# A change to a kernel

A Trainium2 kernel in raw Bass. Each change is traced through the code before it is run; then its result is given, and at the end why.

## The inputs

From the reference program:

~~~python
D_MODEL = 1024
BATCH = 1
SEQ = 256
DEPTH = 1
HEAD_DIM = 64
A_Q_HEADS = D_MODEL // HEAD_DIM
A_KV_HEADS = A_Q_HEADS // 4
A_HALF_WINDOW = 128
B_GROUPS = ((128, 1), (512, 4), (2048, 16))
B_HEADS_PER_GROUP = 4
B_N_HEADS = B_HEADS_PER_GROUP * len(B_GROUPS)
TOTAL_BIAS_HEADS = A_Q_HEADS + B_N_HEADS
N_BUCKETS = 32
MAX_DISTANCE = 1024
N_EXPERTS = 32
TOP_K = 4
D_FF = D_MODEL
SWIGLU_LIMIT = 7.0
SWIGLU_ALPHA = 1.702
EPS = 1e-5
NEG_INF = -1e30
A_Q_W = A_Q_HEADS * HEAD_DIM
A_KV_W = A_KV_HEADS * HEAD_DIM
B_QKV_W = B_N_HEADS * HEAD_DIM
B_OUT_W = B_HEADS_PER_GROUP * HEAD_DIM
IN_WIDTHS = (A_Q_W, A_KV_W, A_KV_W, B_QKV_W, B_QKV_W, B_QKV_W, D_MODEL, D_MODEL)
IN_WIDTH = sum(IN_WIDTHS)
kernel_name = "hybrid_gated_window_dilated_attn_moe"
_drawn_inputs = setup_inputs
def setup_inputs(seed: int = 0) -> dict:
    key = jax.random.key(seed)
    ks = jax.random.split(key, 20)
    nrm = jax.random.normal
    f32 = jnp.float32
    Ly = DEPTH
    return {
        "x": nrm(ks[0], (BATCH, SEQ, D_MODEL), f32),
        "norm_mix": 1.0 + 0.02 * nrm(ks[1], (Ly, D_MODEL), f32),
        "w_in": nrm(ks[2], (Ly, D_MODEL, IN_WIDTH), f32) * D_MODEL ** -0.5,
        "b_in": 0.02 * nrm(ks[3], (Ly, IN_WIDTH), f32),
        "sinks": 0.5 * nrm(ks[4], (Ly, A_Q_HEADS), f32),
        "rel_bias": 0.2 * nrm(ks[5], (N_BUCKETS, TOTAL_BIAS_HEADS), f32),
        "w_branch_a": nrm(ks[6], (Ly, A_Q_W, D_MODEL), f32) * A_Q_W ** -0.5,
        "w_branch_b": nrm(ks[7], (Ly, B_OUT_W, D_MODEL), f32) * B_OUT_W ** -0.5,
        "w_out": nrm(ks[8], (Ly, D_MODEL, D_MODEL), f32) * D_MODEL ** -0.5,
        "norm_ffn": 1.0 + 0.02 * nrm(ks[9], (Ly, D_MODEL), f32),
        "router_w": nrm(ks[10], (Ly, D_MODEL, N_EXPERTS), f32) * D_MODEL ** -0.5,
        "router_b": 0.01 * nrm(ks[11], (Ly, N_EXPERTS), f32),
        "w_gate": nrm(ks[12], (Ly, N_EXPERTS, D_MODEL, D_FF), f32) * D_MODEL ** -0.5,
        "b_gate": 0.01 * nrm(ks[13], (Ly, N_EXPERTS, D_FF), f32),
        "w_up": nrm(ks[14], (Ly, N_EXPERTS, D_MODEL, D_FF), f32) * D_MODEL ** -0.5,
        "b_up": 0.01 * nrm(ks[15], (Ly, N_EXPERTS, D_FF), f32),
        "w_down": nrm(ks[16], (Ly, N_EXPERTS, D_FF, D_MODEL), f32) * D_FF ** -0.5,
        "b_down": 0.01 * nrm(ks[17], (Ly, N_EXPERTS, D_MODEL), f32),
        "norm_final": 1.0 + 0.02 * nrm(ks[18], (D_MODEL,), f32),
    }
def setup_inputs(seed=0):
    import zlib
    import numpy as np
    out = dict(_drawn_inputs(seed))
    spreads = {}
    factors = {'sinks': 64.0,
     'b_gate': 25.131,
     'b_up': 36.86,
     'b_down': 24.117,
     'norm_final': 24.43,
     'norm_mix': 2.826,
     'router_b': 4.802}
    for name, (base, spread) in spreads.items():
        noise = np.random.default_rng([zlib.crc32(name.encode()), seed]).standard_normal(out[name].shape)
        drawn = base * np.exp(spread * noise) if base else spread * noise
        out[name] = __import__('jax').numpy.asarray(drawn.astype(out[name].dtype))
    for name, factor in factors.items():
        out[name] = (out[name] * factor).astype(out[name].dtype)
    return out
~~~

## The kernel

This version passes the check below. Parts that the changes do not touch are left out, as marked.

~~~python
from contextlib import ExitStack
import numpy as np
import concourse.bass as bass
from concourse import mybir
F32 = mybir.dt.float32
F32R = mybir.dt.float32r
I32 = mybir.dt.int32
ALU = mybir.AluOpType
ACT = mybir.ActivationFunctionType
AX = mybir.AxisListType
P = 128
BANK = 512
S, D = 256, 1024
TT = S // P
KC = D // P
DH = 64
QA, KVA = 16, 4
HB, NG = 4, 3
DILATION = (1, 4, 16)
B_HALF = 64
# ... lines 21 to 26 stand in the diff
FAR = 1000.0
LIMIT, ALPHA, EPS, NEG = 7.0, 1.702, 1e-5, -1e30
SCALE = DH ** -0.5
T_QA, T_KA, T_VA, T_QB, T_KB, T_VB, T_GA, T_GB, T_END = np.cumsum(
    [0, QA * DH, KVA * DH, KVA * DH, HB * NG * DH, HB * NG * DH, HB * NG * DH, D, D]) // P
IN_WIDTH = int(T_END) * P
SLOT = 2 * D
PIECE = SLOT // KC
_QA, _KA, _VA, _QB, _KB, _VB, _GA, _GB, _WB = (int(t) * P // PIECE for t in (
    T_QA, T_KA, T_VA, T_QB, T_KB, T_VB, T_GA, T_GB, T_END))
ORDER = [*range(_QB, _GA), *range(_KA, _QB), *range(_QA, _KA), *range(_GA, _WB)]
Q_B, K_B, V_B, K_A, V_A, Q_A, GATE_A, GATE_B, W_B = *(ORDER.index(p) for p in (_QB, _KB, _VB, _KA, _VA, _QA, _GA, _GB)), _WB
W_A = W_B + 1
W_OUT = W_A + D // PIECE
N_PIECES = W_OUT + D // PIECE
RAW, SPLIT = 3, 3
# ... lines 43 to 53 left out
MATRICES = [(e, j) for e in range(E - 2) for j in range(3)] + [
# ... lines 55 to 60 left out
def t5_buckets(rel):
    half = BUCKETS // 2
# ... lines 63 to 66 left out
def constants():
# ... lines 68 to 73 left out
    onehot = (t5_buckets(rel)[None, :] == np.arange(BUCKETS)[:, None]).astype(np.float32)
    mask = np.zeros((NU, 2 * S), np.float32)
    mask[:QA, np.abs(rel) > A_HALF] = NEG
    for g, d in enumerate(DILATION):
        mask[QA + g * HB:QA + (g + 1) * HB, (rel % d != 0) | (np.abs(rel) > B_HALF * d)] = NEG
    return {"square": square, "onehot": onehot, "mask": mask}
def build(nc, io, out, scratch):
    def chunk(k):
        return slice(k * P, (k + 1) * P)
# ... lines 83 to 88 left out
    def of_chunks(o, half):
        return o.rearrange("p (i c) -> p i c", c=KC)[:, :, half * HALF:(half + 1) * HALF]
    B_PAIRS = 2 * NG
    N_PAIRS = B_PAIRS + QA // 2
    FIRST_SLOT = K_A
# ... lines 94 to 99 stand in the diff
        return NG * (j + 1) if j < 2 else B_PAIRS + j - 1
    def mixed_chunk(j):
        return KC + j if j < 2 else j - 2
    N_GATE = W_B - GATE_A
    ctx = ExitStack()
    def sem(name):
        return ctx.enter_context(nc.semaphore(name))
    def area(at):
        here = [at]
# ... lines 109 to 113 left out
    with ctx:
        psum = ctx.enter_context(nc.psum_tensor("psum", [P, 8 * BANK], F32))
        def bank(i, n=1):
            return psum[:, i * BANK:(i + n) * BANK]
# ... lines 118 to 131 left out
        qbT = place("qbT", [P, HB * NG // 2, S])
        kbT = place("kbT", [P, HB * NG // 2, S])
        vb = place("vb", [P, TT, HB * NG * DH])
        qaT = place("qaT", [P, QA // 2, S])
        kaT = place("kaT", [P, KVA, S])
        va = place("va", [P, TT, KVA * DH])
# ... lines 138 to 140 left out
        windows = place("windows", [P, 2, 2, 3 * P])
        PROBS = 4
        probs = place("probs", [P, PROBS, 2, 2, S])
        probsT = place("probsT", [P, 2, 2, TT, S])
        zeros = probsT[:, 0, 0, 0, 0:P]
# ... lines 146 to 151 left out
        columns = place("columns", [P, int(T_END) + KC])
# ... lines 153 to 166 left out
        total = place("total", [P, NG, 4])
# ... lines 168 to 176 left out
        router_bias = place("router_bias", [P, E])
        gain_ffn = place("gain_ffn", [P, KC])
        hidden_ahead = place("hidden_ahead", [P, KC, CAP])
        eps = place("eps", [P, 1])
        once = place("once", [P, 1])
# ... lines 182 to 190 stand in the diff
        mixA_lo = place("mixA_lo", [P, KC, S], F32R)
        here[0] += D * 4
        at_gu_rows = here[0]
        gu_rows = place("gu_rows", [2 * E, D])
        here[0] += D * 4
# ... lines 196 to 229 left out
        squares = [nc.alloc_sbuf_tensor_at(f"squares{i}", [P, D], F32, offset=at) for i, at in enumerate((at_down_bias, at_xT))]
# ... lines 231 to 241 left out
        ident_in, square_in, rows_in, table_in, gu_rows_in, sinks_in = (sem(n) for n in (
            "ident_in", "square_in", "rows_in", "table_in", "gu_rows_in", "sinks_in"))
# ... lines 244 to 253 left out
        h_done, columns_up, columns_done, table_up, table_done = (sem(n) for n in (
            "h_done", "columns_up", "columns_done", "table_up", "table_done"))
# ... lines 256 to 258 left out
        window_in = [sem(f"window_in{i}") for i in range(2)]
# ... lines 260 to 263 left out
        turned_up, turned_copied, weighed = (sem(n) for n in ("turned_up", "turned_copied", "weighed"))
        gates_done, mix_hi_done, mix_lo_done, branch_b_up, branch_b_done = (sem(n) for n in (
            "gates_done", "mix_hi_done", "mix_lo_done", "branch_b_up", "branch_b_done"))
# ... lines 267 to 292 left out
        def is_value(p):
            return V_B <= p < K_A or p == V_A
# ... lines 295 to 300 left out
        def by_parts(m):
            e, kind = MATRICES[m]
            return e in BY_PARTS and kind < 2
# ... lines 304 to 307 left out
        def released(m, part):
            kind = MATRICES[m][1]
            of_expert = 2 * part + 2 if kind < 2 else part + 1
            if m < TAIL:
                return m // 3 * LOADS + (0 if kind < 2 else 2 * PARTS) + of_expert
            return TAIL // 3 * LOADS + (0, 0, 2 * PARTS, 2 * PARTS, 4 * PARTS, 5 * PARTS)[m - TAIL] + of_expert
        PROJ, SCORE, TURN, PV = (0, 1), (2, 3), (4, 5), (6, 7)
        BRANCH_B, BRANCH_A = (2, 3, 1, 0), (2, 3)
        GU_BIAS, COLUMNS, TABLE = 4, 6, 7
        FIRST_BANKS = ((0, 6), (1, 7))
        def proj_out(p, k):
            if p < len(FIRST_BANKS):
                return bank(FIRST_BANKS[p][k])[:, 0:S]
            return bank(PROJ[p % 2])[:, k * S:(k + 1) * S]
        TABLE_PIECE = 2
# ... lines 323 to 333 stand in the diff
                if p >= RAW:
                    sp.wait_ge(*split(p - RAW))
                dst = raw[:, raw_place(p), :]
                if p < W_B:
                    src = io["w_in"][0].rearrange("(c p) n -> p c n", p=P)[:, :, ORDER[p] * PIECE:(ORDER[p] + 1) * PIECE]
                elif p == W_B:
                    src = io["w_branch_b"][0].rearrange("(c p) n -> p c n", p=P)
                elif p < W_OUT:
                    n0 = (p - W_A) * PIECE
                    src = io["w_branch_a"][0].rearrange("(c p) n -> p c n", p=P)[:, :, n0:n0 + PIECE]
                else:
                    src = io["w_out"][0].rearrange("(q c p) n -> q p c n", c=2, p=P)[p - W_OUT]
                sp.dma_start(dst.rearrange("p (c n) -> p c n", c=src.shape[1]), src).then_inc(raw_in[p % RAW], 16)
            for tt in range(TT):
                sp.dma_start(x_sb[:, tt, :], io["x"][0, tt * P:(tt + 1) * P, :]).then_inc(x_in[tt], 16)
            for half in range(2):
                r = slice(half * KC // 2, (half + 1) * KC // 2)
                sp.dma_start(raw[:, raw_place(0), :].rearrange("p (c n) -> p c n", c=KC)[:, r, :],
                             io["w_in"][0].rearrange("(c p) n -> p c n", p=P)[:, r, ORDER[0] * PIECE:(ORDER[0] + 1) * PIECE]
                             ).then_inc(first_in[half], 16)
            load_piece(1)
            sp.dma_start(square[:, 1:, :], io["square"].rearrange("p (k n) -> p k n", k=4)[:, 1:, :]).then_inc(square_in, 16)
# ... lines 356 to 362 stand in the diff
                [P, KVA * DH])).then_inc(sinks_in, 16)
            sp.dma_start(value_bias[:, KVA * DH:], io["b_in"][:, int(T_VB) * P:int(T_GA) * P].to_broadcast(
                [P, HB * NG * DH])).then_inc(sinks_in, 16)
            weights_of = [io[name][0].rearrange("e (p c) n -> e p c n", c=KC) for name in ("w_gate", "w_up", "w_down")]
            def load(m, c0, c1, signal):
                e, kind = MATRICES[m]
                sp.dma_start(ring[m % RING][:, c0:c1, :].rearrange("p c n -> p (c n)"),
                             weights_of[kind][e][:, c0:c1, :].rearrange("p c n -> p (c n)")).then_inc(signal, 16)
            def load_half(m, part):
                load(m, part * HALF, (part + 1) * HALF, place_in[m % RING])
            def load_rest(before, first):
                def free(m, part):
                    sp.wait_ge(used, before + released(m - RING, part))
                steps = 0
                for c0, c1 in zip(OPENING, OPENING[1:]):
                    if c1 % HALF and first:
                        steps += 1
                        sp.wait_ge(first_used, steps)
# ... lines 381 to 403 left out
                for m in range(3 * RING, TAIL):
# ... lines 405 to 407 left out
                    elif MATRICES[m][1] == 0:
# ... lines 409 to 440 left out
            sp.wait_ge(piece_up, W_B)
            load_half(0, 1)
            load_piece(N_PIECES - 4)
            sp.wait_ge(weighed, N_PAIRS)
# ... lines 445 to 447 left out
            sp.wait_ge(piece_up, W_OUT)
            load_half(3, 1)
            sp.wait_ge(sum_done, W_OUT - W_A)
            load_half(1, 0)
            sp.wait_ge(*split(N_PIECES - 2))
            load_half(4, 0)
            sp.wait_ge(piece_up, W_OUT + 2)
            load_split_place(N_PIECES - 3)
            sp.wait_ge(piece_up, W_OUT + 3)
            load_split_place(N_PIECES - 2)
            sp.wait_ge(x2_up, 2 * TT)
            load_split_place(N_PIECES - 1)
            sp.wait_ge(*split(N_PIECES - 1))
            sp.wait_ge(h2_left, TT)
            sp.wait_ge(h2_right, TT)
            load_half(4, 1)
            sp.wait_ge(sumsq_done, TT + 1)
            sp.dma_start(down_bias[:, :], io["b_down"][0]).then_inc(down_bias_in, 16)
            load_rest(0, True)
            sp.wait_ge(passes_done, 1)
            n = sp.value_load(further[0:1, 0:1], min_val=0, max_val=PASSES - 1)
            with sp.If(n > 0):
                with sp.Fori(1, n + 1) as p:
                    for m in range(RING):
                        last = max(range(m, len(MATRICES), RING))
                        sp.wait_ge(used, p * PASS_LOADS + (released(last, PARTS - 1) - PASS_LOADS))
# ... lines 474 to 476 left out
            sp.wait_ge(used, n * PASS_LOADS + (PASS_LOADS - LOADS))
            sp.dma_start(gain_final, io["norm_final"].unsqueeze(0).to_broadcast([P, D])).then_inc(gain_in, 16)
            for tt in range(TT):
                for half in range(2):
                    cols = slice(half * BANK, (half + 1) * BANK)
                    sp.wait_ge(result_done, 2 * tt + half + 1)
                    sp.dma_start(out[0, tt * P:(tt + 1) * P, cols], result[:, tt, cols]).then_inc(y_out, 16)
            sp.wait_ge(y_out, 2 * 16 * TT)
        @block.gpsimd
        def _(pool):
            for half in range(2):
                r = slice(half * SLOT // 2, (half + 1) * SLOT // 2)
                pool.wait_ge(first_hi, half + 1)
                nc.gpsimd.tensor_tensor(piece_lo[:, 0, r], raw[:, raw_place(0), r], piece_hi[:, 0, r].bitcast(F32),
                                        ALU.subtract).then_inc(first_lo, 1)
            pool.wait_ge(table_out, 16)
# ... lines 493 to 500 stand in the diff
            def root_of_sum(at, later=0):
                squared[0] += 1
                act.wait_ge(sumsq_done, squared[0] + later * TT)
                nc.scalar.activation(stats[:, at:at + 1], stats[:, at:at + 1], ACT.Sqrt, bias=eps[:, :],
                                     scale=1.0 / D).then_inc(root_done, 1)
            def split_hi(p):
# ... lines 507 to 511 left out
                nc.scalar.copy(piece_hi[:, p % SPLIT, :], raw[:, raw_place(p), :]).then_inc(hi_done, 1)
            def load_table(i, function):
                nc.scalar.activation(unused[:, i:i + 1], one[:, :], function)
            act.dma_start(ident, io["square"][:, 0:P]).then_inc(ident_in, 16)
            bias_rows = io["b_in"][0].rearrange("(t n) -> t n", n=P)
            for r in (slice(0, 32), slice(32, int(T_END))):
                act.dma_start(rows[r, :], bias_rows[r, :]).then_inc(rows_in, 16)
            act.dma_start(rows[int(T_END):, :], io["norm_mix"][0].rearrange("(t n) -> t n", n=P)).then_inc(rows_in, 16)
# ... lines 520 to 527 left out
            for c in range(KC):
# ... lines 529 to 531 left out
                nc.scalar.activation(hT_hi[:, c, :], bank(2 + c // 2)[:, (c % 2) * S:(c % 2 + 1) * S], ACT.Copy,
                                     scale=columns[:, g:g + 1]).then_inc(hT_hi_done, 1)
            for p in range(1, SPLIT):
                split_hi(p)
            def copy_piece(p):
                act.wait_ge(piece_up, p + 1)
                for k in range(2):
                    src = proj_out(p, k)
                    t = 2 * ORDER[p] + k
                    if p == K_A:
                        g = 2 * (t - int(T_KA))
                        for half in range(2):
                            r = slice(half * DH, (half + 1) * DH)
# ... lines 545 to 554 stand in the diff
            def exps(w):
                act.wait_ge(logits_done, w + 1)
# ... lines 557 to 563 stand in the diff
                    v = more[:, w - NG + 1:w + 1, :]
                    last = nc.scalar.activation(v, v, ACT.Exp)
                elif w >= B_PAIRS:
                    v = more[:, w, :]
                    last = nc.scalar.activation(v, v, ACT.Exp)
                last.then_inc(exps_done, 1)
            def copy_turned(w):
                if w >= 2:
# ... lines 572 to 582 stand in the diff
                v = gates[:, i].rearrange("p f s -> p (f s)")
                nc.scalar.activation(v, v, ACT.Sigmoid).then_inc(gates_done, 1)
            for p in range(W_B + 1):
                slot_no = p - FIRST_SLOT
                if p == TABLE_PIECE + 2:
                    act.wait_ge(table_done, 1)
                    act.dma_start(scratch, table).then_inc(table_out, 16)
# ... lines 590 to 599 left out
                if slot_no + 2 == N_PAIRS - 1:
                    act.wait_ge(scores_up, N_PAIRS)
                    for j, name in enumerate(("b_gate", "b_up")):
                        act.dma_start(gu_rows[j * E:(j + 1) * E, :], io[name][0]).then_inc(gu_rows_in, 16)
                    act.dma_start(router_bias[:, :], io["router_b"].to_broadcast([P, E])).then_inc(moe_in, 16)
                    act.dma_start(gain_ffn[:, :], io["norm_ffn"][0].rearrange("(p c) -> p c", c=KC)).then_inc(moe_in, 16)
# ... lines 606 to 613 left out
            act.dma_start(router[:, :, :], io["router_w"][0].rearrange("(p c) e -> p c e", c=KC)).then_inc(moe_in, 16)
            act.wait_ge(gu_bias_up, 1)
            nc.scalar.copy(gu_bias[:, :, :, :].rearrange("p e c j -> p (c j) e"),
                           bank(GU_BIAS).rearrange("p (k e) -> p k e", e=E)).then_inc(gu_bias_done, 1)
            split_hi(W_B + SPLIT)
            for m in range(W_OUT - W_A):
                act.wait_ge(sum_done, m + 1)
                nc.scalar.copy(mergedT_hi[:, 2 * m:2 * m + 2, :].rearrange("p c s -> p (c s)"),
# ... lines 622 to 625 left out
            for tt in range(TT):
# ... lines 627 to 631 left out
                nc.scalar.copy(h2T[tt][:, 0:KC // 2, :], bank(2 * tt).rearrange("p (c s) -> p c s", s=P)).then_inc(h2T_left, 1)
                root_of_sum(8 + tt)
            for tt in range(TT):
                act.wait_ge(shift_done, tt + 1)
                nc.scalar.activation(weights[:, tt, :], logits[:, tt, :], ACT.Exp,
                                     bias=few[:, tt:tt + 1]).then_inc(exp_done, 1)
            def copy_gathered(pair, to=xT):
                for k in range(KC):
# ... lines 640 to 643 left out
                    at = k % (KC // 2) * 2 * CAP
                    last = nc.scalar.activation(to[:, k, :], bank(DOWN if k < KC // 2 else GATHER)[:, at:at + 2 * CAP],
# ... lines 646 to 652 left out
            with act.Fori(0, n_passes) as p:
# ... lines 654 to 658 left out
                def copy_left(it):
                    act.wait_ge(gu_half, it + 1)
                    nc.scalar.copy(gu[:, 0:BANK].rearrange("p (c i) -> p i c", c=HALF), every(bank(GU))).then_inc(gu_left, 1)
                def sigmoids(it):
                    for half in range(2):
                        f = slice(half * KC // 2, (half + 1) * KC // 2)
                        act.wait_ge(gate_done, 2 * it + half + 1)
                        nc.scalar.activation(sig[:, f, :], gate_c[:, f, :], ACT.Sigmoid, scale=ALPHA).then_inc(sig_done, 1)
                def expert(pair, odd, gathered=None, to=xT):
# ... lines 668 to 674 left out
                    nc.scalar.copy(y_half[:, :], bank(DOWN)).then_inc(y_copied, 1)
# ... lines 676 to 691 left out
                nc.scalar.copy(y_half[:, :], bank(DOWN)).then_inc(y_copied, 1)
# ... lines 693 to 702 left out
        def _(pe):
            mm, tr = nc.tensor.matmul, nc.tensor.transpose
            def mm3(o, a_hi, a_lo, b_hi, b_lo, first, last, **more):
                mm(o, a_hi, b_hi, start=first, stop=False, **more)
                mm(o, a_hi, b_lo, start=False, stop=False, **more)
                return mm(o, a_lo, b_hi, start=False, stop=last, **more)
            pe.wait_ge(zeros_done, 1)
            for _ in range(WARM):
                mm(bank(TABLE)[:, 0:P], zeros, zeros, start=True, stop=True)
# ... lines 712 to 723 left out
            def project(p):
# ... lines 725 to 733 left out
                hi = piece_hi[:, p % SPLIT, :].rearrange("p (c n) -> p c n", c=KC)
                lo = piece_lo[:, p % SPLIT, :].rearrange("p (c n) -> p c n", c=KC)
                values = is_value(p)
                if p < len(FIRST_BANKS):
                    def term(w, x, first, last, w_done=None, x_done=None):
                        for c in range(KC):
# ... lines 740 to 743 left out
                            for k in range(2):
                                done = mm(proj_out(p, k), w[:, c, k * P:(k + 1) * P], x[:, c, :],
                                          start=first and c == 0, stop=last and c == KC - 1)
                        return done
                    if p == 0:
                        term(hi, hT_hi, True, False, first_hi, hT_hi_done)
                        term(hi, hT_lo, False, False, None, hT_lo_done)
                        term(lo, hT_hi, False, True, first_lo).then_inc(piece_up, 1)
                    else:
                        pe.wait_ge(hi_done, 1)
                        term(hi, hT_hi, True, False)
                        term(hi, hT_lo, False, False)
                        pe.wait_ge(*split(1))
                        term(lo, hT_hi, False, True).then_inc(piece_up, 1)
                    return
                for k in range(2):
                    o = bank(PROJ[p % 2])[:, k * S:(k + 1) * S]
# ... lines 761 to 766 stand in the diff
                last.then_inc(piece_up, 1)
            def scores(w):
                t = tile_of(w)
                if w == 0:
                    pe.wait_ge(qkv_copied, V_B)
                if w == B_PAIRS:
                    pe.wait_ge(keys_done, 1)
                if w >= B_PAIRS:
                    done = Q_A + (w - B_PAIRS) // 2 + 1
                    pe.wait_ge(qkv_copied, done - n_values(done))
                if w >= 1:
                    pe.wait_ge(logits_done, w)
                for iq in range(2):
# ... lines 780 to 786 stand in the diff
                pe.wait_ge(norm_done, w + 1)
# ... lines 788 to 794 stand in the diff
                    last.then_inc(turned_up, 1)
            def weigh(w):
                pe.wait_ge(turned_copied, 2 * w + 2)
                pe.wait_ge(values_copied, n_values(K_A) if w < B_PAIRS else n_values(GATE_A))
                j = w // NG if w < B_PAIRS else w - B_PAIRS + 2
                if j >= 2:
                    pe.wait_ge(mix_lo_done, j - 1)
                first, final = (w % NG == 0, w % NG == NG - 1) if w < B_PAIRS else (True, True)
                for jt in range(TT):
                    for i in range(2):
                        if w < B_PAIRS:
                            col = (w % NG * HB + w // NG * 2 + i) * DH
                            values = vb[:, jt, col:col + DH]
# ... lines 808 to 814 stand in the diff
            for p in range(1, W_B):
                project(p)
                if p == TABLE_PIECE:
                    pe.wait_ge(table_in, 48)
                    pe.wait_ge(qkv_copied, len(FIRST_BANKS))
                    mm(bank(TABLE)[0:NU, :], rel_sb, onehot, start=True, stop=True).then_inc(table_up, 1)
# ... lines 821 to 831 left out
            hi, lo = parts(W_B, 2)
            pe.wait_ge(mix_lo_done, 2)
            def branch_b(k):
                if k >= 2:
                    pe.wait_ge(gate_copied, N_GATE)
                for f in (2 * k, 2 * k + 1):
                    for c in range(2):
                        o = bank(BRANCH_B[k])[:, f % 2 * S:(f % 2 + 1) * S]
                        r = slice(f * P, (f + 1) * P)
                        last = mm3(o, hi[:, c, r], lo[:, c, r], mixB_hi[:, c, :], mixB_lo[:, c, :], c == 0, c == 1)
# ... lines 842 to 849 left out
            for m in range(W_OUT - W_A):
                hi, lo = parts(W_A + m, KC)
# ... lines 852 to 855 left out
                for k in range(2):
                    r = slice(k * P, (k + 1) * P)
                    for c in range(KC):
                        if m == 0 and k == 0:
                            pe.wait_ge(mix_lo_done, 2 + c + 1)
                        last = mm3(bank(BRANCH_A[m % 2])[:, k * S:(k + 1) * S], hi[:, c, r], lo[:, c, r],
                                   mixA_hi[:, c, :], mixA_lo[:, c, :], c == 0, c == KC - 1)
                last.then_inc(piece_up, 1)
                if m == 0:
                    pe.wait_ge(gu_rows_in, 32)
                    pe.wait_ge(turned_copied, 2 * N_PAIRS)
# ... lines 867 to 869 left out
            def turn_tokens(tt):
                pe.wait_ge(h2_left, tt + 1)
                pe.wait_ge(h2_right, tt + 1)
                for c in range(KC):
                    last = tr(bank(2 * tt + c // 4)[:, (c % 4) * P:(c % 4 + 1) * P], h2[:, tt, chunk(c)], ident)
                    if c % 4 == 3:
                        last.then_inc(h2T_up, 1)
            def route(tt, within=None):
                for c in range(KC):
# ... lines 879 to 882 left out
                    last = mm(bank(LOGITS[tt])[:, 0:E], h2T[tt][:, c, :], router[:, c, :], start=c == 0, stop=c == KC - 1)
                last.then_inc(logits_up, 1)
            pe.wait_ge(gu_bias_done, 1)
            for m in range(N_PIECES - W_OUT):
                hi, lo = parts(W_OUT + m, 2)
                pe.wait_ge(merged_lo_done, m + 1)
                for tt in range(TT):
                    for k in range(2):
# ... lines 891 to 893 left out
                        r = slice(tt * P, (tt + 1) * P)
                        for nb in range(2):
                            cols = slice(nb * BANK, (nb + 1) * BANK)
                            last = mm3(bank(Y + 2 * tt + nb), mergedT_hi[:, c, r], mergedT_lo[:, c, r],
                                       hi[:, k, cols], lo[:, k, cols], c == 0, False, skip_group_check=True)
# ... lines 899 to 906 left out
            def gather_first(tt, half):
                for c in range(half * KC // 2, (half + 1) * KC // 2):
                    at = c % (KC // 2) * 2 * CAP
# ... lines 910 to 912 left out
            def rank_first():
                pe.wait_ge(chosen_done, 1)
                mm(bank(RANKS[0])[:, 0:E], tri, chosen[:, 0, :], start=True, stop=True).then_inc(rank_up, 1)
# ... lines 916 to 928 left out
            mm(bank(RANKS[1])[:, 0:E], tri, at_edge[:, 1, :], start=False, stop=True).then_inc(rank_up, 1)
            pe.wait_ge(chosen_done, 2)
            mm(bank(COUNT)[:, 0:E], ones, chosen[:, 0, :], start=True, stop=False)
            mm(bank(COUNT)[:, 0:E], ones, chosen[:, 1, :], start=False, stop=True).then_inc(count_up, 1)
# ... lines 933 to 1021 left out
            def step(p, e, m0, first=False, bias=False):
                it = p * E + e
                odd = m0 // 3 % 2
                pair = p * PAIRS + (e - odd) // 2
                gathers = pair + 1 if odd else None
                if e >= 2 * LATE - 2:
                    gathers = pair + 1 + odd if e < 2 * LATE else None
                gate_up(p, it, odd, pair, m0, it, gathers, first,
                        xT_late if e // 2 == LATE else xT)
                turn_gate_up(it, 0)
                if first:
                    return_tokens(1, 0)
                else:
                    y_taken(it)
                    add_to_tokens(0)
                turn_gate_up(it, 1)
                if first:
                    return_tokens(1, 1)
                else:
                    add_to_tokens(1)
                if bias:
                    add_down_bias(p)
                if first:
                    pe.wait_ge(weightT_done, p + 1)
                def before_chunk(k):
                    if k == 0 and gathers is not None:
                        pe.wait_ge(xT_half, gathers + 1)
                    if k == KC - 2:
                        if gathers is not None:
                            pe.wait_ge(xT_done, gathers + 1)
                        turn_spread(it)
                down = arrived(p, m0 + 2)
                for h in range(PARTS):
                    pe.wait_ge(hidden_done, 2 * it + 2 * h // PARTS + 1)
                    down_part(bank(DOWN), h, down, hidden, before_chunk)
# ... lines 1057 to 1093 left out
            with pe.Fori(0, n_passes) as p:
                for e in range(HEAD):
                    step(p, e, 3 * e, first=e == 0)
                for e in range(HEAD, E - 2):
                    step(p, e, 3 * e, bias=e == BIAS_EXPERT)
# ... lines 1099 to 1104 left out
        def _(dve):
            v = nc.vector
            done = [0]
            def step(ins):
                done[0] += 1
                ins.then_inc(vec, 1)
                dve.wait_ge(vec, done[0])
            def inverse_rms(at, n):
                dve.wait_ge(root_done, n)
                step(v.reciprocal(stats[:, at:at + 1], stats[:, at:at + 1]))
            def split_lo(p):
# ... lines 1116 to 1118 left out
                v.tensor_tensor(piece_lo[:, p % SPLIT, :], raw[:, raw_place(p), :],
                                piece_hi[:, p % SPLIT, :].bitcast(F32), ALU.subtract).then_inc(lo_done, 1)
# ... lines 1121 to 1128 left out
            for t0, t1, scale in ((T_QA, T_KA, SCALE), (T_KA, T_QB, 1.0), (T_QB, T_KB, SCALE), (T_KB, T_END + KC, 1.0)):
                r = slice(int(t0), int(t1))
                last = v.tensor_scalar(columns[:, r], bank(COLUMNS)[:, r], scale, None, ALU.mult)
            last.then_inc(columns_done, 1)
            for half in range(2):
                r = slice(half * SLOT // 2, (half + 1) * SLOT // 2)
                dve.wait_ge(first_in[half], 16)
                v.tensor_copy(piece_hi[:, 0, r], raw[:, raw_place(0), r]).then_inc(first_hi, 1)
            for c in range(KC):
                dve.wait_ge(hT_hi_done, 2 * (c // 2) + 2)
                g = int(T_END) + c
                v.scalar_tensor_tensor(hT_lo[:, c, :], bank(2 + c // 2)[:, (c % 2) * S:(c % 2 + 1) * S],
                                       columns[:, g:g + 1], hT_hi[:, c, :].bitcast(F32), ALU.mult,
                                       ALU.subtract).then_inc(hT_lo_done, 1)
            def copy_gates(p):
                dve.wait_ge(piece_up, p + 1)
                for k in range(2):
                    t = 2 * ORDER[p] + k
                    f = t - int(T_GA)
                    last = v.tensor_scalar(gates[:, f // KC, f % KC, :], bank(PROJ[p % 2])[:, k * S:(k + 1) * S],
                                           columns[:, t:t + 1], None, ALU.add)
                last.then_inc(gate_copied, 1)
            def logits_of(w):
                if w >= PROBS:
                    dve.wait_ge(turned_up, 2 * (w - PROBS) + 2)
                dve.wait_ge(window_in[w % 2], 16 * (w // 2 + 1))
                dve.wait_ge(scores_up, w + 1)
                head = heads_of(w)
                for i in range(2):
# ... lines 1158 to 1165 stand in the diff
                    sk = sinks[:, head:head + 2].unsqueeze(2).to_broadcast([P, 2, 2])
                    v.tensor_tensor(more[:, w, :].rearrange("p (i q) -> p i q", i=2), sk,
                                    minus_peak[:, w, :].rearrange("p (i q) -> p i q", i=2), ALU.add).then_inc(logits_done, 1)
                elif w % NG == NG - 1:
                    step(last)
                    own = slice(w - NG + 1, w + 1)
                    step(v.tensor_reduce(both[:, 0, :], minus_peak[:, own, :].rearrange("p g c -> p c g"), AX.X, ALU.min))
                    v.tensor_tensor(more[:, own, :], both[:, 0:1, :].to_broadcast([P, NG, 4]), minus_peak[:, own, :],
                                    ALU.subtract).then_inc(logits_done, 1)
                else:
                    last.then_inc(logits_done, 1)
            def normalise(w):
                if w < B_PAIRS:
                    if w % NG == 0:
                        own = slice(w, w + NG)
                        dve.wait_ge(exps_done, w + NG)
                        step(v.tensor_tensor(total[:, :, :], den[:, own, :], more[:, own, :], ALU.mult))
                        step(v.tensor_reduce(both[:, 1, :], total[:, :, :].rearrange("p g c -> p c g"), AX.X, ALU.add))
                        step(v.reciprocal(both[:, 1, :], both[:, 1, :]))
                        step(v.tensor_tensor(ratio[:, own, :], more[:, own, :], both[:, 1:2, :].to_broadcast([P, NG, 4]),
                                             ALU.mult))
                else:
                    dve.wait_ge(exps_done, w + 1)
                    step(v.tensor_tensor(den[:, w, :], den[:, w, :], more[:, w, :], ALU.add))
                    step(v.reciprocal(ratio[:, w, :], den[:, w, :]))
# ... lines 1191 to 1203 stand in the diff
                split_lo(p)
            def copy_values(p):
                dve.wait_ge(sinks_in, 48)
                dve.wait_ge(piece_up, p + 1)
                r0 = 0 if p == V_A else (1 + p - V_B) * PIECE
                dst = va[:, :, :] if p == V_A else vb[:, :, (p - V_B) * PIECE:(p - V_B + 1) * PIECE]
                v.tensor_tensor(dst, bank(PROJ[p % 2]).rearrange("p (k s) -> p k s", k=2),
                                value_bias[:, r0:r0 + PIECE].unsqueeze(1).to_broadcast([P, TT, PIECE]),
                                ALU.add).then_inc(values_copied, 1)
            for p in range(1, W_B + 1):
# ... lines 1214 to 1220 stand in the diff
                if is_value(p - 1):
                    copy_values(p - 1)
                if p - 1 >= GATE_A:
                    copy_gates(p - 1)
                if 0 <= slot_no + 2 < N_PAIRS:
# ... lines 1226 to 1231 left out
                if p - 1 == K_A:
                    dve.wait_ge(qkv_copied, K_A + 1 - n_values(K_A + 1))
                    v.tensor_copy(kaT[DH:P, 0::2, :], kaT[0:DH, 0::2, :])
                    v.tensor_copy(kaT[0:DH, 1::2, :], kaT[DH:P, 1::2, :]).then_inc(keys_done, 1)
# ... lines 1236 to 1248 left out
            for m in range(W_OUT - W_A):
# ... lines 1250 to 1256 left out
                v.tensor_tensor(products[:, m % 2, :], products[:, m % 2, :], g[:, 1, :], ALU.add).then_inc(sum_done, 1)
                dve.wait_ge(sum_done, m + 1)
                dve.wait_ge(merged_hi_done, m + 1)
                v.tensor_tensor(mergedT_lo[:, 2 * m:2 * m + 2, :].rearrange("p c s -> p (c s)"), products[:, m % 2, :],
                                mergedT_hi[:, 2 * m:2 * m + 2, :].bitcast(F32).rearrange("p c s -> p (c s)"),
                                ALU.subtract).then_inc(merged_lo_done, 1)
# ... lines 1263 to 1271 left out
            def copy_right(tt):
                for half, done_sem in enumerate((h2_left, h2_right)):
                    dve.wait_ge(x2_up, 2 * tt + half + 1)
                    cols = slice(half * BANK, (half + 1) * BANK)
                    v.tensor_tensor(by_chunk(h2[:, tt, :], half), in_order(bank(Y + 2 * tt + half)),
                                    in_order(x_sb[:, tt, cols]), ALU.add).then_inc(done_sem, 1)
# ... lines 1278 to 1281 left out
            def first_choice(tt):
                inverse_rms(8 + tt, TT + tt + 1)
                dve.wait_ge(logits_up, tt + 1)
                step(v.scalar_tensor_tensor(logits[:, tt, :], bank(LOGITS[tt])[:, 0:E], stats[:, 8 + tt:9 + tt],
                                            router_bias[:, :], ALU.mult, ALU.add))
                step(v.max(top8[:, tt, :], logits[:, tt, :]))
# ... lines 1288 to 1290 left out
            def count_edge(tt):
                dve.wait_ge(above_done, tt + 1)
                step(v.tensor_reduce(few[:, 2 + tt:3 + tt], above[:, tt, :], AX.X, ALU.add))
                v.tensor_scalar(few[:, tt:tt + 1], top8[:, tt, 0:1], -1.0, None, ALU.mult).then_inc(shift_done, 1)
                step(v.tensor_tensor_scan(running[:, tt, :], ones[:, 0:E], at_edge[:, tt, :], few[:, 2 + tt:3 + tt],
                                          ALU.mult, ALU.add))
            def final_choice(tt):
# ... lines 1298 to 1300 left out
                v.tensor_tensor(chosen[:, tt, :], above[:, tt, :], at_edge[:, tt, :], ALU.add).then_inc(chosen_done, 1)
                dve.wait_ge(chosen_done, tt + 1)
                step(v.tensor_scalar(running[:, tt, :], chosen[:, tt, :], -FAR, FAR, ALU.mult, ALU.add))
            def rank_of(tt):
                dve.wait_ge(rank_up, tt + 1)
                step(v.tensor_tensor(rank[:, tt, 0:E], running[:, tt, :], bank(RANKS[tt])[:, 0:E], ALU.add))
# ... lines 1307 to 1336 left out
            step(v.tensor_reduce(few[0:1, 8:9], bank(COUNT)[0:1, 0:E], AX.X, ALU.max))
            step(v.tensor_scalar(few[0:1, 9:8 + PASSES], limits[0:1, :], few[0:1, 8:9], None, ALU.is_lt))
            step(v.tensor_reduce(few[0:1, 12:13], few[0:1, 9:8 + PASSES], AX.X, ALU.add))
            v.tensor_copy(further[:, :], few[0:1, 12:13]).then_inc(passes_done, 1)
            for p in range(1, PASSES):
                step(v.tensor_scalar(rank[:, :, p * E:(p + 1) * E], rank[:, :, 0:E], float(-CAP * p), None, ALU.add))
            dve.wait_ge(exp_done, TT)
            step(v.tensor_tensor(weights[:, :, :], weights[:, :, :], chosen[:, :, :], ALU.mult))
            step(v.tensor_reduce(few[:, 4:4 + TT], weights[:, :, :], AX.X, ALU.add))
            step(v.reciprocal(few[:, 4:4 + TT], few[:, 4:4 + TT]))
# ... lines 1347 to 1351 left out
            with dve.Fori(0, n_passes) as p:
                def swiglu(it, e, gate_up_used, product):
                    dve.wait_ge(used, gate_up_used)
                    v.tensor_copy(gu[:, BANK:D].rearrange("p (c i) -> p i c", c=HALF), every(bank(GU + 1))).then_inc(gu_right, 1)
                    for half in range(2):
                        f = slice(half * KC // 2, (half + 1) * KC // 2)
                        n = 2 * it + half + 1
                        dve.wait_ge(guT_up, n)
                        v.tensor_tensor(guT[:, f, :, :].rearrange("p c j s -> p (c j) s"),
                                        bank(GU + half).rearrange("p (k s) -> p k s", s=CAP),
                                        gu_bias[:, bass.ds(e, 1), f, :].rearrange("p o c j -> p (o c j)").unsqueeze(2)
                                        .to_broadcast([P, KC, CAP]), ALU.add).then_inc(guT_done, 1)
# ... lines 1364 to 1369 left out
                        v.scalar_tensor_tensor(hidden[:, f, :], hidden[:, f, :], 1.0, gate_c[:, f, :], ALU.add,
# ... lines 1371 to 1407 left out
            for tt in range(TT):
                inverse_rms(16 + tt, n_passes * TT + (TT + tt + 1))
                for half in range(2):
                    cols = slice(half * BANK, (half + 1) * BANK)
# ... lines 1412 to 1415 left out
def kernel(**inputs):
    import concourse.bacc as bacc
    from concourse.bass_utils import run_bass_kernel_spmd
    nc = bacc.Bacc("TRN2", target_bir_lowering=False, num_devices=1)
    given = {name: np.ascontiguousarray(inputs[name]) for name in INPUTS}
    given.update(constants())
    arrays, io = {}, {}
    for name, a in given.items():
# ... lines 1424 to 1430 stand in the diff
~~~

## The check

Each version is built for the chip and then run in the instruction-level simulator with its race detector on. The run must end, and the outputs must be finite and agree with the reference within bounds. A version can fail by a data race, a semaphore race, a deadlock, NaN or inf, wrong values, a read of memory that it has not written, or a refusal by the build. The simulator fills memory that was never written with NaN and refuses most reads of bytes that still belong to an earlier tile.

## Change 1, to the kernel above

~~~diff
--- before.py
+++ after.py
@@ -21,6 +21,8 @@
 A_HALF = 128
 NU = QA + HB * NG
 BUCKETS, MAX_DISTANCE = 32, 1024
+NEAR = 2 * S
+ROW = NEAR + S
 E, TOPK = 32, 4
 CAP = 64
 PASSES = S // CAP
@@ -94,6 +96,14 @@
     MIXED = 2 + QA // 2
     def heads_of(w):
         return QA + w % NG * HB + w // NG * 2 if w < B_PAIRS else 2 * (w - B_PAIRS)
+    def dilated(w):
+        return w < B_PAIRS and w % NG > 0
+    def by_token(o):
+        return o.rearrange("p (u c) -> p u c", c=2)
+    def by_parity(o):
+        return o.rearrange("p (c u) -> p u c", c=2)
+    def keys_of(w):
+        return P if dilated(w) else S
     def tile_of(w):
         return w % NG * 2 + w // NG if w < B_PAIRS else w - B_PAIRS
     def mixed_by(j):
@@ -182,9 +192,9 @@
         assert here[0] <= nc.sbuf_usable_end, (here[0], nc.sbuf_usable_end)
         h = gates[:, 0].rearrange("p c s -> p (c s)").rearrange("p (t d) -> p t d", t=TT)
         probs_flat = probs[:, :, :, :, :].rearrange("p a b c d -> p (a b c d)")
-        onehot = probs_flat[0:BUCKETS, 0:2 * S]
-        table = probs_flat[0:NU, 2 * S:4 * S]
-        rel_sb = probs_flat[0:BUCKETS, 4 * S:4 * S + NU]
+        onehot = probs_flat[0:BUCKETS, 0:NEAR]
+        table = probs_flat[0:NU, NEAR:NEAR + ROW]
+        rel_sb = probs_flat[0:BUCKETS, NEAR + ROW:NEAR + ROW + NU]
         value_bias = gates[:, 1].rearrange("p c s -> p (c s)")[:, 0:(KVA + HB * NG) * DH]
         place, here = area(at_qk)
         mixA_hi = place("mixA_hi", [P, KC, S], F32R)
@@ -323,11 +333,16 @@
         GU, GATHER, DOWN, Y = 0, 2, 3, 4
         LOGITS, RANKS, COUNT = (0, 1), (0, 1), 0
         def window(w, i, iq):
-            return windows[:, w % 2, i, iq * P:iq * P + S]
+            at = 0 if dilated(w) else 1 - iq if w < B_PAIRS else iq * P
+            return windows[:, w % 2, i, at:at + keys_of(w)]
         def mixed(j):
             return (mixB_hi[:, j, :], mixB_lo[:, j, :]) if j < 2 else (mixA_hi[:, j - 2, :], mixA_lo[:, j - 2, :])
         def mix_bank(j):
             return bank(PV[j % 2])[:, 0:S]
+        def weighed_of(j):
+            return mix_bank(j) if j >= 2 else by_parity(mix_bank(j))
+        def in_tokens(o, j):
+            return o[:, ::-1] if j >= 2 else by_token(o)[:, ::-1, :]
         @block.sync
         def _(sp):
             def load_piece(p):
@@ -356,7 +371,7 @@
             load_piece(2)
             sp.dma_start(rel_sb, io["rel_bias"]).then_inc(table_in, 16)
             sp.dma_start(onehot, io["onehot"]).then_inc(table_in, 16)
-            sp.dma_start(table, io["mask"]).then_inc(table_in, 16)
+            sp.dma_start(table[:, 0:NEAR], io["mask"]).then_inc(table_in, 16)
             load_piece(3)
             sp.dma_start(sinks[:, :], io["sinks"].to_broadcast([P, QA])).then_inc(sinks_in, 16)
             sp.dma_start(value_bias[:, 0:KVA * DH], io["b_in"][:, int(T_VA) * P:int(T_QB) * P].to_broadcast(
@@ -493,8 +508,15 @@
             for w in range(N_PAIRS):
                 if w >= 2:
                     pool.wait_ge(logits_done, w - 1)
-                src = bass.AP(scratch.tensor, heads_of(w) * 2 * S, [[1, P], [2 * S, 2], [1, 3 * P]])
-                pool.dma_start(windows[:, w % 2, :, :], src).then_inc(window_in[w % 2], 16)
+                at = heads_of(w) * ROW
+                if dilated(w):
+                    first, apart, n = at + NEAR, 1, P
+                elif w < B_PAIRS:
+                    first, apart, n = at, 2, S + 1
+                else:
+                    first, apart, n = at, 1, 3 * P
+                src = bass.AP(scratch.tensor, first, [[apart, P], [ROW, 2], [1, n]])
+                pool.dma_start(windows[:, w % 2, :, 0:n], src).then_inc(window_in[w % 2], 16)
         @block.scalar
         def _(act):
             squared = [0]
@@ -545,10 +567,15 @@
                             last = nc.scalar.activation(kaT[r, g + half, :], src[r, :], ACT.Identity,
                                                         bias=columns[r, t:t + 1])
                     elif K_B <= p < V_B:
-                        last = nc.scalar.activation(kbT[:, t - int(T_KB), :], src, ACT.Identity,
-                                                    bias=columns[:, t:t + 1])
+                        dst = kbT[:, t - int(T_KB), :]
+                        if p > K_B:
+                            dst, src = by_parity(dst), by_token(src)
+                        last = nc.scalar.activation(dst, src, ACT.Identity, bias=columns[:, t:t + 1])
                     else:
-                        dst = qbT[:, t - int(T_QB), ::-1] if p < K_B else qaT[:, t, ::-1]
+                        if p < K_B:
+                            dst, src = by_parity(qbT[:, t - int(T_QB), :])[:, ::-1, :], by_token(src)
+                        else:
+                            dst = qaT[:, t, ::-1]
                         last = nc.scalar.activation(dst, src, ACT.Identity, bias=columns[:, t:t + 1],
                                                     scale=SCALE)
                 last.then_inc(qkv_copied, 1)
@@ -557,7 +584,7 @@
                 for i in range(2):
                     for iq in range(2):
                         c = 2 * i + iq
-                        v = probs[:, w % PROBS, i, iq, :]
+                        v = probs[:, w % PROBS, i, iq, 0:keys_of(w)]
                         last = nc.scalar.activation(v, v, ACT.Exp, bias=minus_peak[:, w, c:c + 1], scale=-1.0,
                                                     accum_out=den[:, w, c:c + 1])
                 if w < B_PAIRS and w % NG == NG - 1:
@@ -572,11 +599,12 @@
                     act.wait_ge(weighed, w - 1)
                 for i in range(2):
                     act.wait_ge(turned_up, 2 * w + i + 1)
-                    nc.scalar.copy(probsT[:, w % 2, i].rearrange("p a b -> p (a b)"),
-                                   bank(TURN[i])).then_inc(turned_copied, 1)
+                    n = TT * keys_of(w)
+                    nc.scalar.copy(probsT[:, w % 2, i].rearrange("p a b -> p (a b)")[:, 0:n],
+                                   bank(TURN[i])[:, 0:n]).then_inc(turned_copied, 1)
             def mix_hi(j):
                 act.wait_ge(weighed, mixed_by(j))
-                nc.scalar.copy(mixed(j)[0][:, ::-1], mix_bank(j)).then_inc(mix_hi_done, 1)
+                nc.scalar.copy(in_tokens(mixed(j)[0], j), weighed_of(j)).then_inc(mix_hi_done, 1)
             def mixes_after(w):
                 return [j for j in range(MIXED) if mixed_by(j) == w + 1]
             def gate(i):
@@ -761,6 +789,7 @@
                     r = slice(k * P, (k + 1) * P)
                     for c in range(KC):
                         if values:
+                            r = slice(k, S, 2) if V_B < p < V_B + NG else slice(k * P, (k + 1) * P)
                             last = mm3(o, hT_hi[:, c, r], hT_lo[:, c, r], hi[:, c, :], lo[:, c, :], c == 0, c == KC - 1)
                         else:
                             last = mm3(o, hi[:, c, r], lo[:, c, r], hT_hi[:, c, :], hT_lo[:, c, :], c == 0, c == KC - 1)
@@ -780,7 +809,9 @@
                     for i in range(2):
                         r = slice(i * DH, (i + 1) * DH)
                         q, k = (qbT[r, t, :], kbT[r, t, :]) if w < B_PAIRS else (qaT[r, t, :], kaT[r, t // 2, :])
-                        last = mm(bank(SCORE[i])[:, iq * S:(iq + 1) * S], q[:, iq * P:(iq + 1) * P], k,
+                        if dilated(w):
+                            k = k[:, iq * P:(iq + 1) * P]
+                        last = mm(bank(SCORE[i])[:, iq * S:iq * S + keys_of(w)], q[:, iq * P:(iq + 1) * P], k,
                                   start=True, stop=True)
                 last.then_inc(scores_up, 1)
             def turn(w):
@@ -788,7 +819,7 @@
                 for i in range(2):
                     if w >= 1:
                         pe.wait_ge(turned_copied, 2 * w - 1 + i)
-                    for jt in range(TT):
+                    for jt in range(keys_of(w) // P):
                         for iq in range(2):
                             at = jt * S + iq * P
                             last = tr(bank(TURN[i])[:, at:at + P], probs[:, w % PROBS, i, iq, jt * P:(jt + 1) * P], ident)
@@ -808,7 +839,11 @@
                         else:
                             kv = (w - B_PAIRS) // 2
                             values = va[:, jt, kv * DH:(kv + 1) * DH]
-                        last = mm(mix_bank(j)[i * DH:(i + 1) * DH, :], values, probsT[:, w % 2, i, jt, :],
+                        queries, turned = slice(0, S), probsT[:, w % 2, i, jt, :]
+                        if dilated(w):
+                            queries = chunk(jt)
+                            turned = probsT[:, w % 2, i, 0, queries]
+                        last = mm(mix_bank(j)[i * DH:(i + 1) * DH, queries], values, turned,
                                   start=first and jt == 0, stop=final and jt == TT - 1)
                 last.then_inc(weighed, 1)
             project(0)
@@ -1158,8 +1193,9 @@
                     for iq in range(2):
                         c = 2 * i + iq
                         floor = 3.0e38 if w < B_PAIRS else minus_sinks[:, head + i:head + i + 1]
+                        n = keys_of(w)
                         last = v.tensor_tensor_reduce(
-                            probs[:, w % PROBS, i, iq, :], bank(SCORE[i])[:, iq * S:(iq + 1) * S], window(w, i, iq), -1.0,
+                            probs[:, w % PROBS, i, iq, 0:n], bank(SCORE[i])[:, iq * S:iq * S + n], window(w, i, iq), -1.0,
                             floor, ALU.add, ALU.min, minus_peak[:, w, c:c + 1])
                 if w >= B_PAIRS:
                     step(last)
@@ -1191,13 +1227,14 @@
                 for i in range(2):
                     for iq in range(2):
                         c = 2 * i + iq
-                        p = probs[:, w % PROBS, i, iq, :]
+                        p = probs[:, w % PROBS, i, iq, 0:keys_of(w)]
                         last = v.tensor_scalar(p, p, ratio[:, w, c:c + 1], None, ALU.mult)
                 last.then_inc(norm_done, 1)
             def mix_lo(j):
                 dve.wait_ge(mix_hi_done, j + 1)
                 hi, lo = mixed(j)
-                v.tensor_tensor(lo[:, ::-1], mix_bank(j), hi[:, ::-1].bitcast(F32), ALU.subtract).then_inc(mix_lo_done, 1)
+                v.tensor_tensor(in_tokens(lo, j), weighed_of(j), in_tokens(hi, j).bitcast(F32),
+                                ALU.subtract).then_inc(mix_lo_done, 1)
             def mixes_after(w):
                 return [j for j in range(MIXED) if mixed_by(j) == w + 1]
             for p in range(1, SPLIT):
@@ -1214,7 +1251,8 @@
                 slot_no = p - FIRST_SLOT
                 if p == TABLE_PIECE + 1:
                     dve.wait_ge(table_up, 1)
-                    v.tensor_tensor(table, table, bank(TABLE)[0:NU, :], ALU.add).then_inc(table_done, 1)
+                    step(v.tensor_tensor(table[:, NEAR:], table[:, 1:NEAR:2], bank(TABLE)[0:NU, 1::2], ALU.add))
+                    v.tensor_tensor(table[:, 0:NEAR], table[:, 0:NEAR], bank(TABLE)[0:NU, :], ALU.add).then_inc(table_done, 1)
                 if p == TABLE_PIECE + 2:
                     dve.wait_ge(sinks_in, 48)
                     v.tensor_scalar(minus_sinks[:, :], sinks[:, :], -1.0, None, ALU.mult)
@@ -1424,7 +1462,7 @@
         arrays[f"in_{name}"] = a
         io[name] = nc.dram_tensor(f"in_{name}", a.shape, mybir.dt.from_np(a.dtype), kind="ExternalInput").ap()
     out = nc.dram_tensor("out", (1, S, D), F32, kind="ExternalOutput").ap()
-    scratch = nc.dram_tensor("bias_table", (NU, 2 * S), F32, kind="Internal").ap()
+    scratch = nc.dram_tensor("bias_table", (NU, ROW), F32, kind="Internal").ap()
     build(nc, io, out, scratch)
     r = run_bass_kernel_spmd(nc, [arrays], core_ids=[0])
     return r.results[0]["out"]
~~~

### Trace

1. Hunks in order.
- `NEAR` = 512, `ROW` = 768.
- Helpers `dilated`, `by_token`, `by_parity`, `keys_of` (128 keys for w = 1, 2, 4, 5).
- `table` becomes [28, 768] and `rel_sb` moves inside `probs_flat`.
- `window` offsets; `weighed_of`, `in_tokens` views.
- Mask DMA fills `table[:, 0:NEAR]`; `table_in` counts unchanged.
- Pool window DMA: new start, partition step and length; `window_in`.
- `copy_piece`: parity layout for `qbT` and, when `p > K_B`, `kbT`.
- `exps`, `copy_turned`, `turn`, `logits_of`, `normalise`: narrowed to `keys_of(w)`.
- `mix_hi`, `mix_lo`: 3-D views for j < 2.
- `project`: strided `r` for value pieces.
- `scores`: half of k, banks 2, 3.
- `weigh`: half-width outputs into banks 6, 7.
- DVE: one added `step` writes `table[:, NEAR:]`.
- `scratch` becomes [28, 768].

2. Constants. PIECE = 256; tiles 0, 8, 10, 12, 18, 24, 30, 38, 46; `ORDER` = 6..14, 4, 5, 0..3, 15..22; Q_B 0, K_B 3, V_B 6, K_A 9, V_A 10. Piece K_B+g and V_B+g hold group g (4 heads x 64 = 256 columns).

3. Table placement. `probs_flat` has 4096 columns; onehot 0..511, table 512..1279, rel_sb 1280..1307: disjoint and inside. They lie in probs slots 0 and 1 (1024 columns each); the old layout reached column 1051, also slot 1. Can `logits_of` overwrite the table before `act.dma_start(scratch, table)` has read it? `logits_of(w)` waits on `window_in`, whose DMA follows `pool.wait_ge(table_out, 16)`, so the table is already in DRAM.

4. The added DVE step. It reads mask columns 1, 3, .., 511 and `bank(TABLE)[0:NU, 1::2]` (256 elements each, one PSUM input, start partition 0) and writes columns 512..767. Is the mask loaded? `table_up` follows `pe.wait_ge(table_in, 48)`, all three DMAs. The next instruction overwrites `table[:, 0:NEAR]`, which the step reads; `step` waits on `vec` in between, so the extract adds the bias once. `table_done` fires on the second instruction, after the first has completed; the ACT DMA behind `act.wait_ge(table_done, 1)` reads 768 written columns. `vec` is counted by `done[0]`, so the extra step shifts later waits consistently.

5. Meaning of the old window. The old source gives partition a, column c of half iq the table index n = a + 128·iq + c. Queries were reversed: position m = 128·iq + a holds token 255 − m. So key − query = c − 255 + m = n − 255, up to a sign fixed by `rel`, whose definition is left out. The new indices are tested against n = key − query + 255.

6. New q layout. `by_token(src)[p, u, c]` = token 2u + c; destination `by_parity(..)[:, ::-1, :]` element [u, c] is position c·128 + 127 − u. Position iq·128 + a holds token 2(127 − a) + iq = 254 − 2a + iq. All three Q_B pieces take this, matching the shared mix bank.

7. Undilated B pairs (w = 0, 3). Keys stay natural (`p > K_B` false for group 0). Needed n = k − (254 − 2a + iq) + 255 = 2a + k + 1 − iq. The DMA gives windows[a, j] = row[2a + j], j < 257, and `window` starts at `1 - iq`: j = k + 1 − iq. Equal. Largest index 254 + 256 = 510 < 512; largest j read is 256, which was written; 257 ≤ 384 columns.

8. Dilated pairs. Dilations 4 and 16 are even, so the mask kills every key of opposite parity. `kbT` position c·128 + u holds token 2u + c, so `k[:, iq*P:(iq+1)*P]` holds keys 2u + iq. Needed n = 2(u + a) + 1, which is entry u + a of the odd extract. The DMA starts at `at + NEAR`, step 1 per partition, 128 long: entry a + u ≤ 254 < 256. Equal. The second head is `ROW` further; for w = 5, head 26, row 27 ends at 27·768 + 512 + 254 = 21502 < 21504. `tile_of(1)` = 2 is piece K_B+1, `tile_of(5)` = 5 is piece K_B+2: both parity-ordered. Offset zero is in every row, so each row has an unmasked key. A pairs keep the old addressing with pitch 768, top index 510.

9. Scores to probsT for w = 1. `scores` writes columns 0..127 and 256..383 of banks 2, 3; `logits_of` reads exactly those. `probs[..., 0:128]` is written, exponentiated, scaled, then turned with jt = 0 only: `at` = 0 and 128. `copy_turned` takes n = 256 columns into `probsT[:, 1, i, 0, 0:256]`. Nothing beyond is read by `weigh`, which uses index 0 and `chunk(jt)`. `turned_up` still rises once per i; `scores_up`, `weighed`, `norm_done` once per w. The removed transposes carried no wait.

10. Values. `V_B < p < V_B + NG` selects p = 7, 8; `r = slice(k, 256, 2)` gives 128 stationary columns, so `vb[:, k]` partition u is token 2u + k. `weigh` pairs `vb[:, jt]` with queries `chunk(jt)` of parity jt and keys 2u + jt: consistent. p = 6 and p = 10 keep contiguous `r`; the non-value branch never sees the reassigned `r`. Is a strided stationary operand legal? The step is along the free dimension; the Trainium skill, "TensorE: Matmul & The Clock Gate", describes weight loads with a column step, and says nothing on float32r there. The start offset is element-aligned.

11. Accumulation in the mix bank, j = 0, bank 6. w = 0: jt = 0 issues `start=True` for i = 0 (partitions 0..63) and i = 1 (64..127), different quadrants, all 256 columns. The Trainium skill, "PSUM — Partial Sum Buffer", states that a first matmul clears bits per bank and written quadrants, so i = 1 leaves the bits of i = 0 alone. w = 1, 2 have `start=False` and add onto columns 0..127 (jt 0) and 128..255 (jt 1), whose bits w = 0 set. The only `stop` falls on w = 2, jt = 1, columns 128..255; is the left half left unfinished? The same page says the last flag has no observable effect on hardware, and each quadrant pair still gets one start and one stop, the stop issued last. Whether the builder tracks groups per column is not printed. j = 1 repeats this in bank 7 with w = 3..5.

12. Un-permuting. `weighed_of(0)[u, c]` = position c·128 + u, token 254 − 2u + c by step 6. `in_tokens` element [u, c] is token 2(127 − u) + c: the same. `mix_hi` writes all 256 columns; `mix_lo` reads them after `dve.wait_ge(mix_hi_done, j + 1)`, which also keeps ACT and DVE off the bank together. The group combination in `normalise` indexes by (partition, c = 2i + iq), identical tokens for all three groups.

13. Weighing. Every index recomputed agrees with n = key − query + 255, no semaphore count moves, and every narrowed read lies inside a narrowed write. The riskiest new access is the read of `table[:, 1:NEAR:2]` just before its overwrite, closed by the wait inside `step`. The residual risk is a builder objection to the half-width `stop` or the strided float32r weights, which the printed lines do not show. The forecast is a pass.

Verdict before the run: it passes the check (chance of passing: 77 in 100).

### Result

The version passed the check. It also gave the right result on a Trainium2 chip.

## Why change 1 passed

A near version failed with a data race:

~~~text
RaceCondition: Single-core race (core 0)
WRITE(probs_62) without proper synchronization with prior op READ(probs_62) which is DVE instruction #27, but this WRITE is only synchronized with DVE instructions through #24.
Prior Instruction I-6753 : DVE TensorTensor wait:S[table_up]>=1 out=[dt.float32@probs_62_set+1024:[[4096, 28], [1, 256]]] in=[dt.float32@probs_62_set+513:[[4096, 28], [2, 256]], dt.float32@psum_set+3585:[[4096, 28], [2, 256]]] op=AluOpType.add 
[cut]
~~~

From that version to this one:

~~~diff
--- before.py
+++ after.py
@@ -1252,5 +1252,5 @@
                 if p == TABLE_PIECE + 1:
                     dve.wait_ge(table_up, 1)
-                    v.tensor_tensor(table[:, NEAR:], table[:, 1:NEAR:2], bank(TABLE)[0:NU, 1::2], ALU.add)
+                    step(v.tensor_tensor(table[:, NEAR:], table[:, 1:NEAR:2], bank(TABLE)[0:NU, 1::2], ALU.add))
                     v.tensor_tensor(table[:, 0:NEAR], table[:, 0:NEAR], bank(TABLE)[0:NU, :], ALU.add).then_inc(table_done, 1)
                 if p == TABLE_PIECE + 2:
~~~

The version holds where the new odd-column extract reads the table just before the in-place add overwrites it. The first DVE instruction reads `table[:, 1:NEAR:2]` and writes `table[:, NEAR:]`. The next writes `table[:, 0:NEAR]`, which covers those columns.

`step` closes this: it increments `vec` on the first instruction and runs `dve.wait_ge(vec, done[0])` before the second.

The near version lacks that `step`. Its prior instruction, I-6753, is the extract: it waits on `table_up`, reads `probs_62_set+513` (table start 512, plus 1) at step 2 for 256 elements, reads `psum_set+3585` (bank 7 at 3584, plus 1) and writes `+1024`. The writer is cut from the message; it is likely the add into `table[:, 0:NEAR]`, synchronised only through DVE #24 while the read is #27.

The rule comes from the message: a write over bytes that an earlier DVE instruction reads needs a wait or an explicit drain, even on one engine. The Trainium skill, "VectorE: DVE Perf Modes", measures stale data for a same-engine read after a write and does not state the write-after-read case. Whether the near version would add the bias twice on a chip is not run. In the kernel before the change the add stood alone after `dve.wait_ge(table_up, 1)`, with no earlier DVE reader of `table` printed.

The trace in hindsight. Step 4 decided it, and step 13 named the same read of `table[:, 1:NEAR:2]` and the wait inside `step`. Step 13 is too broad in saying that no semaphore count moves: the added `step` raises `vec` by one, as step 4 says, and the later waits on `vec` move with it.

Step 5 inferred n = key − query + 255 from the old addressing, with `rel` left out. Step 3 covered only `logits_of`, and step 4 took the `table_in` wait at its printed count. Steps 10 and 11 left the builder's behaviour open.

The result settles those doubts for these shapes and inputs: the build and the simulator accepted the strided `r = slice(k, S, 2)` weights and the half-width `stop`, and the correct values, in the simulator and on the chip, bear out the parity indices of steps 6 to 8 and 12.

To carry over. When an added DVE instruction reads columns that the next DVE instruction overwrites in place, check for a semaphore wait or an explicit drain between the two; the race detector does not accept program order on DVE in their place.
